# A change to a kernel

A Trainium2 kernel in raw Bass. Each change is traced through the code before it is run; then its result is given, and at the end why.

## The inputs

From the reference program:

~~~python
D_MODEL = 2048
BATCH = 1
SEQ = 256
DEPTH = 1
MEM_LEN = 256
A_HEADS = 6
A_HEAD_DIM = 128
A_KV_RANK = 256
IDX_HEADS = 16
IDX_DIM = 64
TOPK_MAX = 256
Q_BLOCK = 128
B_HEADS = 12
B_KV_HEADS = 2
B_HEAD_DIM = 64
WINDOW = 128
BAND_BLOCK = 128
C_HEADS = 4
C_HEAD_DIM = 128
NUM_BUCKETS = 32
MAX_DISTANCE = 128
EPS = 1e-6
A_WIDTH = A_HEADS * A_HEAD_DIM
B_WIDTH = B_HEADS * B_HEAD_DIM
B_KV_WIDTH = B_KV_HEADS * B_HEAD_DIM
C_WIDTH = C_HEADS * C_HEAD_DIM
N_BRANCH = 3
IN_SIZES = (A_WIDTH, A_KV_RANK, IDX_HEADS * IDX_DIM, IDX_DIM, IDX_HEADS, A_WIDTH,
            B_WIDTH, B_KV_WIDTH, B_KV_WIDTH, B_WIDTH,
            C_WIDTH, C_WIDTH,
            N_BRANCH * D_MODEL)
IN_COLS = sum(IN_SIZES)
N_META = 16
POOL_WIDTH = D_MODEL // 2
POOL_WINDOWS = (2, 4, 8, 16)
N_POOL_GROUPS = len(POOL_WINDOWS)
POOL_GROUP_DIM = POOL_WIDTH // N_POOL_GROUPS
CONV_WIDTH = D_MODEL // 2
CONV_KERNEL = 31
D_FF = 4 * D_MODEL
IN_COLS_2 = POOL_WIDTH + 2 * CONV_WIDTH + 2 * D_MODEL
def setup_inputs(seed=0):
    out = dict(first_inputs(seed))
    for name, value in second_inputs(seed + 1).items():
        if name != "x":
            out[name + "_2"] = value
    return out
def setup_inputs(seed=0):
    import zlib
    import numpy as np
    out = dict(_drawn_inputs(seed))
    spreads = {}
    factors = {'norm_g': 2.907,
     'kv_norm_g': 8.0,
     'idx_k_ln_g': 4.277,
     'idx_k_ln_b': 7.786,
     'q_norm_a': 8.0,
     'k_norm_a': 8.0,
     'q_norm_b': 8.0,
     'k_norm_b': 8.0,
     'sinks_b': 200.0,
     'mem_norm_g': 8.0,
     'q_norm_c': 8.0,
     'k_norm_c': 8.0,
     'gate_bias': 8.0,
     'b_dw_2': 200.0,
     'conv_ln_b_2': 200.0,
     'meta_2': 6.211,
     'g_pre_mix_2': 8.0,
     'pool_scale_2': 8.0,
     'conv_ln_g_2': 64.0,
     'g_post_mix_2': 8.0,
     'g_pre_mlp_2': 8.0,
     'g_post_mlp_2': 8.0}
    for name, (base, spread) in spreads.items():
        noise = np.random.default_rng([zlib.crc32(name.encode()), seed]).standard_normal(out[name].shape)
        drawn = base * np.exp(spread * noise) if base else spread * noise
        out[name] = __import__('jax').numpy.asarray(drawn.astype(out[name].dtype))
    for name, factor in factors.items():
        out[name] = (out[name] * factor).astype(out[name].dtype)
    return out
~~~

## The kernel

This version passes the check below. Parts that the changes do not touch are left out, as marked.

~~~python
import math
from contextlib import ExitStack
import numpy as np
import concourse.bass as bass
from concourse import mybir
F32 = mybir.dt.float32
F32R = mybir.dt.float32r
ALU = mybir.AluOpType
ACT = mybir.ActivationFunctionType
AX = mybir.AxisListType.X
P = 128
D = 2048
KT = D // P
# ... lines 14 to 16 left out
A_HEADS, B_HEADS, C_HEADS = 6, 12, 4
# ... lines 18 to 20 left out
BUCKETS, MAX_DISTANCE = 32, 128
KV_RANK = 256
A_W, B_W, C_W = 768, 768, 512
# ... lines 24 to 28 left out
TAKEN = -3.0e38
GROUP = 256
ROW = 512
SLAB = 4
STAGES = 8
PAIRS = 4
A_CKV, I_Q, I_K = 768, 1024, 2048
A_GATE = 2128
MIX = 5712
# ... lines 38 to 45 stand in the diff
COL, _at = {}, 0
for _name, _n in ROWS0 + ROWS1 + [(n, 1) for n in HALF_ROWS] + [("w_dw_2", DW_ROWS)]:
    COL[_name] = _at
    _at += _n
N0 = sum(n for _, n in ROWS0)
N1 = sum(n for _, n in ROWS1) + len(HALF_ROWS)
PARAM_GROUPS = [(0, N0), (N0, N1), (N0 + N1, DW_ROWS // 2), (N0 + N1 + DW_ROWS // 2, DW_ROWS // 2)]
PARAMS = _at
POOL_ORDER = (3, 2, 1, 0)
POOL_WINDOWS = (2, 4, 8, 16)
KB = 1024
def bucket_starts():
    n = np.arange(T, dtype=np.int32)
    exact = BUCKETS // 2
    nf = np.maximum(n, 1).astype(np.float32)
    large = exact + (np.log(nf / np.float32(exact)) / np.float32(math.log(MAX_DISTANCE / exact))
                     * np.float32(BUCKETS - exact)).astype(np.int32)
    b = np.where(n < exact, n, np.minimum(large, BUCKETS - 1))
    return [int(np.argmax(b == k)) for k in range(BUCKETS)] + [T]
# ... lines 65 to 90 left out
class Part:
    def __init__(self, w, col0, slabs, rhs, ready=None, width=None, cols=GROUP, stride=GROUP, row0=0, rows=None, fine=False):
        self.w, self.col0, self.slabs, self.rhs, self.width, self.cols, self.stride, self.row0 = w, col0, slabs, rhs, width, cols, stride, row0
        self.ready, self.rows, self.by_rows, self.fine = ready, rows, cols == ROW, fine
# ... lines 95 to 109 left out
def build(nc, A, out):
    ctx = ExitStack()
    with ctx:
# ... lines 113 to 124 left out
        params = at("params", 64, [P, PARAMS])
        ident = at("ident", 66, [P, P])
        ones = at("ones", 66.5, [P, P])
# ... lines 128 to 134 left out
        Z = 85
        hT = at("hT", Z, [P, KT, 2, T], F32R)
        late = at("late", Z + 32, [P, 26, T])
        mem_pair = at("mem_pair", Z + 32, [P, KT, 2, T], F32R)
        bkv = at("bkv", Z + 58, [P, 2, 2 * P])
        mem_in = at("mem_in", Z + 64, [P, 2, D])
        x_in = at("x_in", Z + 80, [P, 2, D])
        prow = at("prow", Z + 97, [P, 4, P])
        relb = at("relb", Z + 99, [BUCKETS, A_HEADS + B_HEADS])
        relT = at("relT", Z + 99.5, [A_HEADS + B_HEADS, BUCKETS])
# ... lines 145 to 168 left out
        rs = at("rs", 75.5, [P, 76])
# ... lines 170 to 200 left out
        aux = ctx.enter_context(nc.psum_tensor("aux", [P, 4, 512], F32))
        NB = A_HEADS + B_HEADS
        bias_dram = nc.dram_tensor("bias_rows", [NB, 2 * T], F32, kind="Internal")
# ... lines 204 to 222 left out
        def s(name):
            if name not in S:
                S[name] = sem(name)
            return S[name]
        starts = bucket_starts()
        A = {n: (v[0] if v.shape[0] == 1 else v) for n, v in A.items()}
        def column(name, k=0):
            return params[:, COL[name] + k:COL[name] + k + 1]
        RS = {"x": 0, "mem": 2, "ik": 4, "ck": 6, "aq": 14, "ckv": 26, "ak": 28, "cq": 40, "bq": 48, "bk": 72}
# ... lines 232 to 239 left out
        HEADS = [("A", h) for h in range(A_HEADS)] + [("C", h) for h in range(C_HEADS)] + [("B", h) for h in range(B_HEADS)]
        HEAD_AT = {"late": {17 + 4 * h: h for h in range(6)},
                   "w_up_a": {4 + 4 * h: 6 + h for h in range(8)},
                   "w_up_c": {3 + 4 * h: 14 + h for h in range(8)}}
        META_AT = 4
        UP_B, HEADS_END = 11, 44
        MERGED_AT = {"w_up_b": {UP_B * r + 12: r for r in range(3)}, "w_o": {1: 3}}
        RESIDUAL_AT = {"w_o": {8 * r + 9: r for r in range(3)}, "glu_in": {0: 3}}
        SQUARES_AT = {"w_o": {8 * r + 8: r for r in range(3)}, "glu_in": {0: 3}}
# ... lines 249 to 254 stand in the diff
            return table.get(n - lag)
        def head_cols(kind, t):
            if kind == "C":
                return t * T, (t + 1) * T
            return (0, P) if t == 0 else (P, 3 * P)
        def logits_of(n):
            a, b = (lg, ptb) if HEADS[n][0] == "A" else (lg_bc, ptb_bc)
            width = 4 * P if HEADS[n][0] == "C" else 3 * P
            return a[:, n % 2, 0:width], b[:, n % 2, 0:width], width
# ... lines 264 to 269 left out
        class Tokens:
            def __init__(self, pair, first):
                self.pair, self.first = pair, first
            def __getitem__(self, at):
                _, k, half, cols = at
                return self.pair[:, k, half, self.first + cols.start:self.first + cols.stop]
        def by_rows(w, col0, slabs, lhs, ready=None):
            return Part(w, col0, slabs, None, ready, cols=ROW, stride=ROW, rows=lhs)
        u_rows = Tokens(uT, META)
        jobs = {}
        order = [
            ("mem_kv", Job(2, [by_rows(A["w_mem_kv"], 0, [2] * 8, mem_pair, ("pair_ready", 0))], 2)),
            ("ikw", Job(1, [Part(A["w_in"], I_K, full, rhs_of(hT), ("pair_ready", 8), cols=P)], 2)),
# ... lines 283 to 288 left out
        for w, b, slabs, before in (("w_up_a", 0, 3, 0), ("w_up_c", 2, 2, 3), ("w_up_b", 1, 3, 5)):
# ... lines 290 to 304 left out
        for q in range(4):
            order.append((f"w_up{q}", Job(8, [Part(A["w_up_2"], q * D, full, rhs_of(u2), ("pair_ready", 24), fine=q == 0)], 2)))
            order.append((f"w_down{q}", Job(4, [Part(A["w_down_2"], 0, [2] * 8, None, ("f_ready", 8 * q), cols=ROW, stride=ROW, row0=q * KT, rows=f_pair)], 2, LAST if q == 3 else 0)))
# ... lines 308 to 313 left out
        def load_slab(sp, job, i, u, idx):
# ... lines 315 to 318 left out
            sp.wait_ge(split_done, n + 1)
            sp.sem_inc(issued, 1)
            rows = slice((p.row0 + k) * P, (p.row0 + k + kt) * P)
            src = p.w[rows, bass.ds(p.col0 + step * p.stride, p.cols)] if p.stride else p.w[POOL_ORDER[step], :, :]
            sp.dma_start((stage_rows if p.by_rows else stage)[:, slot, 0:kt, 0:p.cols], src.rearrange("(k p) n -> p k n", p=P)).then_inc(landed[slot], 16)
        def round_high(act, job, i, u, idx):
# ... lines 325 to 330 left out
            act.activation(high[:, pr, 0:kt, 0:p.cols], src[:, slot, 0:kt, 0:p.cols], ACT.Copy).then_inc(high_done, 1)
        def subtract_low(dve, job, i, u, idx):
# ... lines 333 to 337 left out
            dve.tensor_tensor(low[:, pr, 0:kt, 0:p.cols], src[:, slot, 0:kt, 0:p.cols],
                              high[:, pr, 0:kt, 0:p.cols].bitcast(F32), ALU.subtract).then_inc(split_done, 1)
# ... lines 340 to 367 left out
        def by_tile(pe, job, i, u):
            pieces = list(enumerate(job.pieces))[-job.by_tile:]
            for t in range(2):
                for idx, (p, part, k0, kt, _) in pieces:
# ... lines 372 to 379 left out
                    bk = acc[:, 2 * bank + t, 0:p.cols]
                    for k in range(kt):
                        final = k0 + k == sum(p.slabs) - 1
                        high, low = high_rows[:, pr, k, 0:p.cols], low_rows[:, pr, k, 0:p.cols]
# ... lines 384 to 391 left out
        def multiply(pe, job, i, u, beside=None):
            for idx, (p, part, k0, kt, last) in enumerate(job.pieces):
# ... lines 394 to 407 left out
                for k in range(kt if p.rows else 0):
                    first, final = k0 + k == 0, last and k == kt - 1
                    high, low = (v[:, pr, k, 0:p.cols] for v in ((high_rows, low_rows) if p.by_rows else (w_high, w_low)))
                    for t in range(2):
                        bk = acc[:, 2 * bank + t, 0:p.cols]
# ... lines 413 to 416 left out
                for ks, j in [(range(a, min(a + (2 if halved else kt), kt)), j) for a in range(0, kt, 2 if halved else kt)
                              for j in range(0 if p.rows else p.cols // P)]:
# ... lines 419 to 453 left out
        def _(sp):
# ... lines 455 to 457 left out
            def load_rows(group, members, name_of_sem):
                at_row = 0
                for name, n in members:
                    sp.dma_start(prow[at_row:at_row + n, group, :], rows(name)).then_inc(s(name_of_sem), 16)
                    at_row += n
                return at_row
            def other_params():
                at_row = load_rows(1, ROWS1, "params_in")
                for name in HALF_ROWS:
                    for half in range(2):
                        sp.dma_start(prow[at_row:at_row + 1, 1, half * 64:half * 64 + 64], A[name].rearrange("(a n) -> a n", a=1)).then_inc(s("params_in"), 16)
                    at_row += 1
                taps = A["w_dw_2"].rearrange("t (c n) -> (t c) n", n=P)
                for half in range(2):
# ... lines 472 to 492 stand in the diff
            for e in range(8):
                t, r = e // 4, e % 4
                sp.wait_ge(s("rows_ready"), e + 1)
                sp.dma_start(out[0, t * P:(t + 1) * P, r * ROW:(r + 1) * ROW], y_rows[:, t, r * ROW:(r + 1) * ROW]).then_inc(s("stored"), 16)
            sp.wait_ge(s("stored"), 16 * 8)
        @block.gpsimd
        def _(pool):
            link = Chain(pool, pool_link)
            link(pool.memset(ones[:], 1.0))
            link(pool.memset(ident[:], 0.0))
            link(pool.affine_select(out=ident[:], in_=ident[:], compare_op=ALU.not_equal, fill=1.0, base=0,
# ... lines 504 to 508 left out
            pool.sem_inc(s("consts"), 1)
# ... lines 510 to 513 left out
            pool.dma_start(toep[:], bass.AP(bias_dram, 0, [[1, P], [2 * T, NB], [1, T]])).then_inc(s("toep_in"), 16)
# ... lines 515 to 519 left out
            pool.wait_ge(s("flip_copied"), NB // 2)
            pool.affine_select(out=toep[:], in_=toep[:], compare_op=ALU.is_ge, fill=NEG, base=P,
                               pattern=[[0, NB], [-1, T]], channel_multiplier=1).then_inc(s("toep_masked"), 1)
            pool.wait_ge(s("toep_masked"), 1)
            tb = toep[:, A_HEADS:NB, :]
# ... lines 525 to 543 left out
            def load_bias(n):
# ... lines 545 to 549 left out
                cols = slice(branch * D + r * ROW, branch * D + (r + 1) * ROW)
                pool.dma_start(bias_ring[:, n % 2, :], A["gate_bias"][cols].partition_broadcast(P)).then_inc(s(f"bias_in{n % 2}"), 16)
# ... lines 552 to 584 left out
            pool.dma_start(gain_rows[:], A["g_post_mlp_2"].partition_broadcast(P)).then_inc(s("gain_in"), 16)
            pool.wait_ge(s("gain_in"), 16)
            for e in range(6):
                r, t = e // 2, e % 2
                v = y_rows[:, t, r * ROW:(r + 1) * ROW]
                pool.wait_ge(s("row_squared"), e + 1)
                pool.tensor_tensor(v, v, gain_rows[:, r * ROW:(r + 1) * ROW], ALU.mult).then_inc(s("y_scaled"), 1)
        @block.scalar
        def _(act):
# ... lines 594 to 602 stand in the diff
                act.activation(r, r, ACT.Sqrt).then_inc(s("chain_root"), 1)
            def chain_root(c):
                a, b = CHAINS[c]
                act.wait_ge(s("chain_var"), c + 1)
                act.activation(rs[:, a:b], rs[:, a:b], ACT.Sqrt).then_inc(s("chain_root"), 1)
            def high_unit(pair, gain, q, first):
                act.wait_ge(s("turned_pe"), first + q + 1)
                for a in range(2):
                    k = 2 * q + a
# ... lines 612 to 621 stand in the diff
                act.wait_ge(acc_free, 2 + group)
                for t in range(2):
                    act.activation(dst[:, t, :], banks[:, t, :], ACT.Copy, scale=rs_col("mem", t)).then_inc(s("mem_rows"), 1)
# ... lines 625 to 647 stand in the diff
                if n == 13:
                    chain_root(1)
                if n == 14:
                    mem_evacuate(0, mk_rows)
                if n == 15:
                    mem_evacuate(1, mv_rows)
            rounding("mem_kv", beside=beside_mem)
            rounding("ikw")
            def square_steps(name, n):
# ... lines 657 to 692 left out
            def head_steps(name, n):
# ... lines 694 to 701 left out
                if h is not None:
# ... lines 703 to 706 left out
                    for t in range(2):
                        lo, hi = head_cols(kind, t)
                        if kind == "C":
                            act.activation(l[:, lo:hi], aux[:, 0, lo:hi], ACT.Exp, bias=negmax[:, b, t:t + 1], scale=rs_col("cq", t * C_HEADS + c),
                                           accum_out=denom[:, b, t:t + 1]).then_inc(s("exps"), 1)
                            continue
                        act.activation(l[:, lo:hi], l[:, lo:hi], ACT.Exp, bias=negmax[:, b, t:t + 1],
# ... lines 714 to 720 left out
            def beside_early(n):
# ... lines 722 to 735 left out
                if n == 17:
                    for a in range(2):
                        act.activation(ckv_pair[:, a, 0, :], early[:, E_CKV + a, :], ACT.Copy, scale=column("kv_norm_g", a)).then_inc(s("ckv_high"), 1)
# ... lines 739 to 741 left out
            def kv_body(i, u, part):
# ... lines 743 to 748 left out
                for t in range(2):
                    act.activation(kv_rows[:, t, r * ROW:(r + 1) * ROW], banks[:, t, :], ACT.Copy, scale=rs_col("ckv", t)).then_inc(s("kv_rows"), 1)
# ... lines 751 to 764 left out
            def beside_late(name):
                def steps(n):
# ... lines 767 to 773 left out
                    if 0 <= n - FLIP_AT < NB // 2:
# ... lines 775 to 865 left out
            def residual_high(name, n):
                r = RESIDUAL_AT[name].get(n)
                if r is not None:
                    for q in (2 * r, 2 * r + 1):
                        high_scaled(uT, q, 2 + q % 2, META, "g_pre_mix_2", "h1_turned", "u_high")
# ... lines 871 to 875 left out
            def beside_values(n):
                residual_squares("glu_in", n)
                residual_high("glu_in", n)
                if n == 1:
                    act.wait_ge(s("chain_var"), 7)
                    act.activation(rs_1, rs_1, ACT.Sqrt).then_inc(s("chain_root"), 1)
# ... lines 882 to 896 left out
            def layer_norm_steps(n):
# ... lines 898 to 908 left out
                if 0 <= q < 4:
                    act.wait_ge(s("conv_scaled"), q + 1)
                    for k in (2 * q, 2 * q + 1):
                        act.activation(square[:, q % 2, (k % 2) * T:(k % 2 + 1) * T], conv[:, k, :], ACT.Sigmoid,
                                       bias=column("conv_ln_b_2", k), scale=column("conv_ln_g_2", k)).then_inc(s("conv_sig"), 1)
                        act.wait_ge(s("conv_sig"), k + 1)
                        act.activation(conv[:, k, :], conv[:, k, :], ACT.Identity,
                                       bias=column("conv_ln_b_2", k), scale=column("conv_ln_g_2", k)).then_inc(s("conv_affine"), 1)
# ... lines 917 to 926 left out
            def gate_b_body(i, u, part):
                r = 4 * i + u
                banks, group = group_done(act, jobs["conv_gates"], i, u, part)
                if part == 1:
                    for a in range(2):
                        k = 2 * POOL_ORDER[r] + a
                        act.activation(y_pair[:, k, 0, :], banks[:, a, 0:T], ACT.Copy, scale=column("pool_scale_2", k)).then_inc(s("y_high"), 1)
# ... lines 934 to 967 left out
            def last_mixed(n):
# ... lines 969 to 978 left out
                act.activation(rs_2[:, t:t + 1], rs_2[:, t:t + 1], ACT.Sqrt).then_inc(s("chain_root"), 1)
            def beside_wo_2(n):
                mix_high("w_o_2", n)
                if n == 20:
                    act.activation(warm, ones[:, 0:1], ACT.Sqrt)
            stream(act, round_high, "w_o_2", mixed_body, beside=beside_wo_2, lead=last_mixed)
            for q in range(8):
                high_scaled(u2, q, q % 4, 0, "g_pre_mlp_2", "h2_turned", "u2_high")
# ... lines 987 to 993 left out
            def last_down(i, u, part):
                r = 2 * i + u
                for t in range(2):
# ... lines 997 to 1002 left out
                    if r == 3:
                        act.wait_ge(s("chain_var"), 11 + t)
                        act.activation(out_rs[:, t:t + 1], out_rs[:, t:t + 1], ACT.Sqrt).then_inc(s("chain_root"), 1)
# ... lines 1006 to 1009 left out
        def _(pe):
            def products(name, beside=None):
                job = jobs[name]
                if beside:
                    for step in range(job.steps):
                        multiply(pe, job, step // job.unroll, step % job.unroll, beside)
                    return
                repeat(pe, job.steps, job.unroll, lambda i, u: multiply(pe, job, i, u))
# ... lines 1018 to 1024 stand in the diff
                for a in range(2):
                    k = 2 * q + a
# ... lines 1027 to 1053 stand in the diff
            def sum_steps(name, n):
                i = stages(SQUARE_AT[name], n, 1)
                if i is None:
                    return
                kind, r = SQUARED[i]
                pe.wait_ge(s("squared"), i + 1)
                if i == 1:
                    pe.wait_ge(s("ik_ready"), 1)
                if i == 5:
                    pe.wait_ge(s("chain_done"), 4)
                base = SUMS[kind]
                for t in range(2):
                    for a in range(1 if kind == "ik" else 2):
                        v = square[:, i % 2, a * T + t * P:a * T + (t + 1) * P]
                        if kind == "ik":
                            mm = pe.matmul(aux[:, 1, base + t:base + t + 1], v[0:IDX_DIM, :], ones[0:IDX_DIM, 0:1], start=True, stop=True)
                        elif kind == "ckv":
                            mm = pe.matmul(aux[:, 1, base + t:base + t + 1], v, ones[:, 0:1], start=(a == 0), stop=(a == 1))
# ... lines 1072 to 1074 left out
                        else:
                            c = base + t * (A_HEADS if kind == "aq" else C_HEADS) + 2 * r + a
                            mm = pe.matmul(aux[:, 1, c:c + 1], v, ones[:, 0:1], start=True, stop=True)
                mm.then_inc(s("summed"), 1)
            def turn_keys(rows, bank, p, done):
                for a in range(2):
                    h = 2 * p + a
                    for t in range(2):
                        mm = pe.transpose(aux[:, bank, (2 * a + t) * P:(2 * a + t + 1) * P], rows[:, t, h * P:(h + 1) * P], ident[:])
# ... lines 1084 to 1095 left out
            def beside_early(n):
                if n == 0:
# ... lines 1098 to 1100 left out
                    for t in range(2):
                        mm = pe.transpose(aux[:, 2, t * P:(t + 1) * P], ikw[:, t * P:(t + 1) * P], ident[:])
                    mm.then_inc(s("iw_turned"), 1)
                sum_steps("early", n)
                if n == 4:
                    pe.wait_ge(s("ik_diag"), 2)
                    for t in range(2):
                        mm = pe.matmul(aux[:, 1, t * P:(t + 1) * P], ones[:], k_diag[:, t, :], start=True, stop=True)
# ... lines 1109 to 1117 left out
            def head_logits(h):
# ... lines 1119 to 1135 left out
                for t in range(2):
                    lo, hi = head_cols(kind, t)
                    mm = pe.matmul(aux[:, 0, lo:hi], q[:, t * P:(t + 1) * P], k[:, 0:hi - lo], start=True, stop=True)
                mm.then_inc(s("qk"), 1)
            def turn_probs(h):
# ... lines 1141 to 1144 left out
                for c in range(w // P):
                    mm = pe.transpose(aux[:, 2, c * P:(c + 1) * P], l[:, c * P:(c + 1) * P], ident[:])
                mm.then_inc(s("probs_turned"), 1)
            def weigh_values(h):
# ... lines 1149 to 1154 left out
                if kind == "A":
                    v, lo, hi = kv_rows, A_W + c * P, A_W + (c + 1) * P
                elif kind == "C":
                    v, lo, hi = mv_rows, c * P, (c + 1) * P
                else:
                    v, lo, r = bkv, P + c // (B_HEADS // 2) * 64, (c % 2) * 64
                    hi = lo + 64
                    dst = aux[r:r + 64, 3, 0:T]
                if kind == "C":
                    for t in range(2):
                        for st in range(2):
                            at = (2 * t + st) * P
                            mm = pe.matmul(dst[:, t * P:(t + 1) * P], v[:, st, lo:hi], p[:, at:at + P], start=(st == 0), stop=(st == 1))
                else:
                    pe.matmul(dst[:, 0:P], v[:, 0, lo:hi], p[:, 0:P], start=True, stop=True)
                    pe.matmul(dst[:, P:T], v[:, 0, lo:hi], p[:, P:2 * P], start=True, stop=False)
                    mm = pe.matmul(dst[:, P:T], v[:, 1, lo:hi], p[:, 2 * P:3 * P], start=False, stop=True)
# ... lines 1172 to 1177 left out
            def beside_late(name):
                def steps(n):
# ... lines 1180 to 1182 left out
                    if 0 <= n - FLIP_AT < NB // 2:
# ... lines 1184 to 1191 left out
                    if n == 16:
                        pe.wait_ge(s("flip_copied"), NB // 2)
# ... lines 1194 to 1201 left out
                    if n == 54:
                        pe.wait_ge(s("bk_scaled"), 1)
                        pe.wait_ge(s("logits"), A_HEADS)
                        for t in range(2):
                            mm = pe.transpose(aux[:, 0, t * P:(t + 1) * P], bkv[:, t, 0:P], ident[:])
# ... lines 1207 to 1215 left out
            def turn_rows(rows, q, bank, done):
                for a in range(2):
                    k = 2 * q + a
                    for t in range(2):
                        mm = pe.transpose(aux[:, bank, (2 * a + t) * P:(2 * a + t + 1) * P], rows[:, t, k * P:(k + 1) * P], ident[:])
# ... lines 1221 to 1241 left out
            def beside_wo(n):
                merged_turn("w_o", n)
                if n == META_AT:
                    pe.wait_ge(s("meta_in"), 16)
                    pe.wait_ge(s("merged_ready"), 8)
                    for k in range(KT):
                        mm = pe.transpose(aux[:, 0, k * META:(k + 1) * META], meta_in[:, k * P:(k + 1) * P], ident[0:META, 0:META])
                    mm.then_inc(s("meta_turned"), 1)
                residual_turn("w_o", n)
            def beside_values(n):
                residual_turn("glu_in", n)
                if n == 2:
                    pe.wait_ge(s("diag"), 3)
                    pe.matmul(aux[:, 1, 0:META], ones[0:META, :], meta_diag[:], start=True, stop=True)
                    for t in range(2):
                        mm = pe.matmul(aux[:, 1, META + t * P:META + (t + 1) * P], ones[:], diag[:, t, :], start=True, stop=True)
# ... lines 1258 to 1264 left out
            def layer_norm_sums(n):
                if n == LN_SLAB:
                    pe.wait_ge(s("conv_done"), 1)
                    for k in range(8):
                        mm = pe.matmul(aux[:, 1, 0:T], ones[:], conv[:, k, :], start=(k == 0), stop=(k == 7))
                    mm.then_inc(s("conv_sum"), 1)
                r = n - LN_SLAB - 3
                if 0 <= r < 4:
                    pe.wait_ge(s("conv_sq"), r + 1)
                    for a in range(2):
                        mm = pe.matmul(aux[:, 0, 0:T], ones[:], square[:, r % 2, a * T:(a + 1) * T], start=(r == 0 and a == 0), stop=(r == 3 and a == 1))
# ... lines 1276 to 1288 left out
            def turn_tile(q, t):
                for a in range(2):
                    k = 2 * q + a
                    mm = pe.transpose(aux[:, q % 4, (2 * a + t) * P:(2 * a + t + 1) * P], h_rows[:, t, k * P:(k + 1) * P], ident[:])
# ... lines 1293 to 1302 left out
            for q in range(4):
                pe.wait_ge(s("h2_rows"), 4 + q // 2 + 1)
                turn_tile(q, 1).then_inc(s("h2_turned"), 1)
            for q in range(4):
                products(f"w_up{q}", (lambda n: turn_h2(2 + n) if n < 2 else None) if q == 0 else None)
                products(f"w_down{q}", (lambda n: None) if q == 3 else None)
        @block.vector
        def _(dve):
            link = Chain(dve, dve_link)
# ... lines 1312 to 1324 stand in the diff
                for b in range(eighth * BUCKETS // 8, (eighth + 1) * BUCKETS // 8):
                    lo = T - starts[b + 1]
                    hi = T - starts[b] if b else 2 * T
                    mm = dve.tensor_scalar(brow[:, lo:hi], zrow[:, lo:hi], relT[:, b:b + 1], None, ALU.add)
                if eighth < 7:
                    return
                mm.then_inc(s("bias_rows"), 1)
            def variance_of(r, src, inv_d, eps):
                dve.tensor_scalar(r, src, inv_d, eps, ALU.mult, ALU.add).then_inc(s("chain_var"), 1)
                dve.wait_ge(s("chain_root"), 8)
                link(dve.reciprocal(r, r))
            def chain_var(c, *parts):
                for kind, first, src, inv_d, eps in parts:
                    n = src.shape[-1]
                    link.put(dve.tensor_scalar(rs[:, RS[kind] + first:RS[kind] + first + n], src, inv_d, eps, ALU.mult, ALU.add))
                dve.wait_ge(dve_link, link.n)
                dve.sem_inc(s("chain_var"), 1)
            def chain_inverse(c):
                a, b = CHAINS[c]
                dve.wait_ge(s("chain_root"), c + 1)
                link(dve.reciprocal(rs[:, a:b], rs[:, a:b]))
# ... lines 1346 to 1348 left out
            def sums(kind, n):
                return aux[:, 1, SUMS[kind]:SUMS[kind] + n]
            def low_unit(pair, gain, q, first):
                dve.wait_ge(s("pair_high"), 2 * (first + q) + 2)
                for a in range(2):
                    k = 2 * q + a
                    link.put(dve.scalar_tensor_tensor(out=pair[:, k, 1, :], in0=aux[:, q % 4, a * T:(a + 1) * T], scalar=column(gain, k),
                                                      in1=pair[:, k, 0, :].bitcast(F32), op0=ALU.mult, op1=ALU.subtract))
# ... lines 1357 to 1364 stand in the diff
                job = jobs[name]
                def body(i, u, part):
                    banks, group = group_done(dve, job, i, u)
                    g = i * job.unroll + u
                    dve.wait_ge(acc_free, 2 + group)
# ... lines 1370 to 1393 stand in the diff
                    chain_var(1, ("mem", 0, own("mem", 2), 1.0 / D, EPS))
                if n == 13:
                    chain_inverse(1)
            splitting("mem_kv", None, beside=beside_mem)
            def ikw_body(i, u, part):
                banks, group = group_done(dve, jobs["ikw"], i, u)
                dve.wait_ge(acc_free, 2 + group)
                dve.tensor_reduce(ikw[:], banks[:, 0, :].rearrange("p (h t) -> p t h", h=2), AX, ALU.add).then_inc(acc_free, 1)
            splitting("ikw", ikw_body)
            def scale_heads(rows, width, kind, t, h, total):
                v = rows[:, t, h * width:(h + 1) * width]
                link.put(dve.tensor_scalar(v, v, rs_col(kind, t * total + h), None, ALU.mult))
            def index_steps(name, n):
# ... lines 1407 to 1409 left out
                for h in () if first is None else (first, first + 1):
# ... lines 1411 to 1413 left out
                    for t in range(2):
                        lo, hi = head_cols("A", t)
                        dve.scalar_tensor_tensor(out=score[:, lo:hi], in0=lg[:, h % 2, lo:hi], scalar=iw[:, t, h:h + 1], in1=score[:, lo:hi],
# ... lines 1417 to 1420 left out
            def topk_steps(n):
# ... lines 1422 to 1426 left out
                for t in range(2):
                    lo, hi = head_cols("A", t)
                    src = score if r == 0 else work
                    link(dve.max(top8[:, t, :], src[:, lo:hi]))
                    link(dve.match_replace(work[:, lo:hi], top8[:, t, :], src[:, lo:hi], TAKEN))
                if r == TOPK // 8 - 1:
                    dve.tensor_scalar(work[:], work[:], TAKEN / 2, NEG, ALU.is_gt, ALU.mult).then_inc(s("topk"), 1)
            def head_logits(h):
# ... lines 1435 to 1442 left out
                for t in range(2):
                    lo, hi = head_cols(kind, t)
                    if kind == "A":
                        link.put(dve.scalar_tensor_tensor(out=l[:, lo:hi], in0=aux[:, 0, lo:hi], scalar=rs_col("aq", t * A_HEADS + c),
                                                          in1=bias_mask[b][:, lo:hi], op0=ALU.mult, op1=ALU.add))
                    elif kind == "B":
                        link.put(dve.scalar_tensor_tensor(out=l[:, lo:hi], in0=aux[:, 0, lo:hi], scalar=rs_col("bq", t * B_HEADS + c),
                                                          in1=toep[:, A_HEADS + c, T - (hi - lo):T], op0=ALU.mult, op1=ALU.add))
                if kind != "C":
                    dve.wait_ge(dve_link, link.n)
                for t in range(2):
                    lo, hi = head_cols(kind, t)
                    src = aux[:, 0, lo:hi] if kind == "C" else l[:, lo:hi]
# ... lines 1456 to 1461 left out
                elif kind == "C":
                    by_token = rs[:, RS["cq"] + c:RS["cq"] + c + C_HEADS + 1:C_HEADS]
# ... lines 1464 to 1467 left out
            def scale_probs(h):
# ... lines 1469 to 1476 left out
                for t in range(2):
                    lo, hi = head_cols(kind, t)
                    link(dve.tensor_scalar(l[:, lo:hi], l[:, lo:hi], denom[:, b, t:t + 1], None, ALU.mult))
# ... lines 1480 to 1501 left out
            def beside_early(n):
# ... lines 1503 to 1514 left out
                if n == 3:
                    chain_inverse(2)
                    for t in range(2):
                        dve.tensor_scalar(k_diag[:, t, :], ident[:], rs_col("ik", t), None, ALU.mult).then_inc(s("ik_diag"), 1)
# ... lines 1519 to 1530 left out
                if n == 18:
                    dve.wait_ge(s("ckv_high"), 2)
                    for a in range(2):
                        link.put(dve.scalar_tensor_tensor(out=ckv_pair[:, a, 1, :], in0=early[:, E_CKV + a, :], scalar=column("kv_norm_g", a),
# ... lines 1535 to 1594 left out
            def gated_product(name, n0, beside):
                job = jobs[name]
                def body(i, u, part):
# ... lines 1598 to 1600 left out
                    cols = slice(r * ROW, (r + 1) * ROW)
# ... lines 1602 to 1611 left out
                    for t in range(2):
                        if n0 == 0:
                            dve.tensor_tensor(merged[:, t, cols], banks[:, t, :], gate[:, t, 0:ROW], ALU.mult).then_inc(s("gate_used"), 1)
# ... lines 1615 to 1622 left out
                    for t in range(2):
                        dve.tensor_tensor(merged[:, t, cols], merged[:, t, cols], gate[:, t, 0:ROW], ALU.add).then_inc(s("gate_used"), 1)
# ... lines 1625 to 1644 left out
            def wo_body(i, u, part):
                banks, _ = group_done(dve, jobs["w_o"], i, u)
                r = 2 * i + u
                cols = slice(r * ROW, (r + 1) * ROW)
                if r == 0:
                    dve.wait_ge(s("x_back"), 16)
                for t in range(2):
                    dve.tensor_tensor(h_rows[:, t, cols], banks[:, t, :], x_rows[:, t, cols], ALU.add).then_inc(s("h1_rows"), 1)
                dve.wait_ge(s("h1_rows"), 2 * r + 2)
                dve.sem_inc(acc_free, 1)
            def residual_low(name, n):
                r = RESIDUAL_AT[name].get(n if name == "glu_in" else n - 1)
                if r is not None:
                    for q in (2 * r, 2 * r + 1):
                        low_scaled(uT, q, 2 + q % 2, META, "g_pre_mix_2", "u_high", 16)
            def beside_wo(n):
                merged_low("w_o", n)
                if n == META_AT + 1:
                    dve.wait_ge(s("meta_turned"), 1)
                    dve.wait_ge(s("meta_squared"), 4)
                    g0 = COL["g_pre_mix_2"]
                    v = tmp[:, 0, 0:KT * META].rearrange("p (k t) -> p k t", k=KT)
                    link(dve.tensor_tensor(v, aux[:, 0, 0:KT * META].rearrange("p (k t) -> p k t", k=KT),
                                           params[:, g0:g0 + KT].unsqueeze(2).to_broadcast([P, KT, META]), ALU.mult))
# ... lines 1669 to 1672 left out
            def beside_values(n):
# ... lines 1674 to 1679 left out
                if n == 1:
# ... lines 1681 to 1683 left out
                    for t in range(2):
                        dve.tensor_scalar(diag[:, t, :], ident[:], rs_1[:, t:t + 1], None, ALU.mult).then_inc(s("diag"), 1)
                    dve.tensor_scalar(meta_diag[:], ident[0:META, 0:META], rs_1[0:META, 2:3], None, ALU.mult).then_inc(s("diag"), 1)
# ... lines 1687 to 1712 left out
            def conv_taps(count):
                for _ in range(count):
# ... lines 1715 to 1720 left out
                    if tap == 0:
                        if n % 2 == 0:
                            dve.wait_ge(s("glu_done"), pair + 1)
                        ins = dve.tensor_scalar(conv[:, k, :], glu[:, k, 0:T], w, column("b_dw_2", k), ALU.mult, ALU.add)
# ... lines 1725 to 1752 left out
            def grp_body(i, u, part):
# ... lines 1754 to 1758 left out
                for a in range(2):
                    k = 2 * POOL_ORDER[r] + a
                    link.put(dve.scalar_tensor_tensor(out=y_pair[:, k, 1, :], in0=banks[:, a, 0:T], scalar=column("pool_scale_2", k),
# ... lines 1762 to 1818 left out
            def conv_out_body(i, u, part):
                r = 4 * i + u
                banks, _ = group_done(dve, jobs["conv_out"], i, u)
                cols = slice(r * ROW, (r + 1) * ROW)
                dve.wait_ge(s("gate_b_sig"), 2 * r + 2)
                for t in range(2):
                    link.put(dve.tensor_tensor(gate_b[:, t, cols], banks[:, t, :], gate_b[:, t, cols], ALU.mult))
                dve.wait_ge(dve_link, link.n)
                dve.sem_inc(acc_free, 1)
                for t in range(2):
                    dve.tensor_tensor(m[:, t, cols], m[:, t, cols], gate_b[:, t, cols], ALU.add).then_inc(s("m_rows"), 1)
# ... lines 1830 to 1837 left out
            def gained(banks, r, t):
                cols = slice(r * ROW, (r + 1) * ROW)
                link.put(dve.tensor_tensor(mixed[:, t, cols], banks[:, t, :], mix_gain[:, cols], ALU.mult))
# ... lines 1841 to 1880 left out
            def low_h2(q):
                low_scaled(u2, q, q % 4, 0, "g_pre_mlp_2", "u2_high", 24)
# ... lines 1883 to 1896 left out
            def up_body(q):
                job = jobs[f"w_up{q}"]
                def body(i, u, part):
# ... lines 1900 to 1906 left out
                    hi, lo = f_pair[:, bass.ds(g * 2, 2), 0, :], f_pair[:, bass.ds(g * 2, 2), 1, :]
                    link(dve.tensor_copy(hi, v))
                    dve.tensor_tensor(lo, v, hi.bitcast(F32), ALU.subtract).then_inc(s("f_ready"), 1)
# ... lines 1910 to 1927 left out
            def last_down():
# ... lines 1929 to 1933 left out
                cols = slice(3 * ROW, 4 * ROW)
                for t in range(2):
# ... lines 1936 to 1939 left out
                    v = y_rows[:, t, cols]
                    dve.tensor_tensor(v, acc[:, 2 * bank + t, :], v, ALU.add).then_inc(s("down"), 1)
                    dve.wait_ge(s("down"), 24 + 7 + t)
                    link.put(dve.tensor_tensor(tmp[:, t, 0:ROW], v, gain_rows[:, cols], ALU.mult))
# ... lines 1944 to 1961 left out
_NAMES = ["x", "mem", "norm_g", "w_in", "kv_norm_g", "w_kv_up", "idx_k_ln_g", "idx_k_ln_b", "q_norm_a", "k_norm_a",
          "q_norm_b", "k_norm_b", "sinks_b", "mem_norm_g", "w_mem_kv", "q_norm_c", "k_norm_c", "w_up_a", "w_up_b",
          "w_up_c", "gate_bias", "w_o", "rel_bias", "meta_2", "g_pre_mix_2", "w_in_2", "w_pool_grp_2", "pool_scale_2",
          "w_pool_out_2", "w_dw_2", "b_dw_2", "conv_ln_g_2", "conv_ln_b_2", "w_conv_out_2", "w_o_2", "g_post_mix_2",
          "g_pre_mlp_2", "w_up_2", "w_down_2", "g_post_mlp_2"]
# ... lines 1967 to 1978 left out
~~~

## The check

Each version is built for the chip and then run in the instruction-level simulator with its race detector on. The run must end, and the outputs must be finite and agree with the reference within bounds. A version can fail by a data race, a semaphore race, a deadlock, NaN or inf, wrong values, a read of memory that it has not written, or a refusal by the build. The simulator fills memory that was never written with NaN and refuses most reads of bytes that still belong to an earlier tile.

## Change 1, to the kernel above

~~~diff
--- before.py
+++ after.py
@@ -38,8 +38,8 @@
 E_AQ, E_CKV, E_IQ = 0, 6, 8
 L_AGATE, L_BQ, L_BGATE, L_CQ, L_CGATE = 0, 6, 12, 18, 22
 B_KV_COL, B_GATE_COL, B_KV = 3664, 3920, 2
-ROWS0 = [("norm_g", 16), ("mem_norm_g", 16), ("g_pre_mix_2", 16), ("g_pre_mlp_2", 16)]
-ROWS1 = [("pool_scale_2", 8), ("b_dw_2", 8), ("conv_ln_g_2", 8), ("conv_ln_b_2", 8), ("kv_norm_g", 2),
+ROWS0 = [("mem_norm_g", 16)]
+ROWS1 = [("norm_g", 16), ("g_pre_mix_2", 16), ("g_pre_mlp_2", 16), ("pool_scale_2", 8), ("b_dw_2", 8), ("conv_ln_g_2", 8), ("conv_ln_b_2", 8), ("kv_norm_g", 2),
          ("q_norm_a", 1), ("k_norm_a", 1), ("q_norm_c", 1), ("k_norm_c", 1)]
 HALF_ROWS = ["q_norm_b", "k_norm_b", "idx_k_ln_g", "idx_k_ln_b"]
 DW_ROWS = TAPS * (CONV_W // P)
@@ -249,6 +249,8 @@
         MIXED_AT = {"conv_out": {4 * r + 5: r for r in range(3)}, "w_o_2": {1: 3}}
         SILU_AT = {48: 0, 50: 1, 52: 2}
         LATE = {"late": 0, "bkv": 24, "late2": 28}
+        def mem_units(n):
+            return (2, 3) if n == 0 else (n + 3,) if n < 5 else ()
         def rs_col(kind, i=0):
             return rs[:, RS[kind] + i:RS[kind] + i + 1]
         def stages(table, n, lag):
@@ -472,21 +474,18 @@
                     sp.dma_start(prow[0:DW_ROWS // 2, 2 + half, :], taps[half * DW_ROWS // 2:(half + 1) * DW_ROWS // 2, :]).then_inc(s("params_in"), 16)
                 sp.dma_start(relb[:], A["rel_bias"]).then_inc(s("params_in"), 16)
                 sp.dma_start(sinks, A["sinks_b"].partition_broadcast(P)).then_inc(s("sinks_in"), 16)
-            load_rows(0, ROWS0, "params0_in")
             x_of_rows = A["x"][0] if A["x"].shape[0] == 1 else A["x"]
             for name in names:
                 job = jobs[name]
                 if name == "mem_kv":
                     xr = x_of_rows
                     for n in range(2 * job.S):
-                        if n == 1:
-                            sp.wait_ge(s("mem_in1"), 16)
                         load_slab(sp, job, 0, n // job.S, n % job.S)
-                        if n == 2:
+                        if n == 4:
                             for c in range(4):
                                 cols = slice(c * 512, (c + 1) * 512)
                                 sp.dma_start(x_in[:, :, cols], xr[:, cols].rearrange("(t p) d -> p t d", p=P)).then_inc(s("x_in"), 16)
-                        if n == 4:
+                        if n == 9:
                             other_params()
                     continue
                 repeat(sp, job.steps, job.unroll, lambda i, u: [load_slab(sp, job, i, u, idx) for idx in range(job.S)])
@@ -594,9 +593,9 @@
             def rounding(name, body=None, beside=None):
                 stream(act, round_high, name, body, beside=beside)
             head_count = [0]
-            for c in range(4):
-                cols = slice(c * 512, (c + 1) * 512)
-                act.dma_start(mem_in[:, :, cols], A["mem"][:, cols].rearrange("(t p) d -> p t d", p=P)).then_inc(s(f"mem_in{c}"), 16)
+            act.dma_start(prow[0:N0, 0, :], A["mem_norm_g"].rearrange("(a n) -> a n", n=P)).then_inc(s("params0_in"), 16)
+            for c, lo, hi in ((0, 0, 256), (4, 256, 512), (1, 512, 1024), (2, 1024, 1536), (3, 1536, 2048)):
+                act.dma_start(mem_in[:, :, lo:hi], A["mem"][:, lo:hi].rearrange("(t p) d -> p t d", p=P)).then_inc(s(f"mem_in{c}"), 16)
             def root():
                 r = rstd[:, 0:T]
                 act.wait_ge(s("chain_var"), 8)
@@ -612,10 +611,14 @@
                     act.activation(pair[:, k, 0, :], aux[:, q % 4, a * T:(a + 1) * T], ACT.Copy, scale=column(gain, k)).then_inc(s("pair_high"), 1)
             def row_squares(src, kind, t, done):
                 act.activation(junk[:], src[:, t, :], ACT.Square, accum_out=sq[:, RS[kind] + t:RS[kind] + t + 1]).then_inc(s(done), 1)
-            act.wait_ge(s("params_copied"), 1)
+            act.wait_ge(s("consts"), 1)
+            act.activation(rs[:, 0:1], ones[:, 0:1], ACT.Sqrt)
             for q in range(4):
-                high_unit(mem_pair, "mem_norm_g", q, 0)
                 round_high(act, jobs["mem_kv"], 0, 0, q)
+                if q == 0:
+                    act.wait_ge(s("params_copied"), 1)
+                if q < 2:
+                    high_unit(mem_pair, "mem_norm_g", q, 0)
             def mem_evacuate(step, dst):
                 banks, group = group_done(act, jobs["mem_kv"], 0, step)
                 act.wait_ge(s("chain_done"), 2)
@@ -625,23 +628,25 @@
                 act.wait_ge(s("mem_rows"), 2 * step + 2)
                 act.sem_inc(acc_free, 1)
             def beside_mem(n):
-                if n < 4:
-                    high_unit(mem_pair, "mem_norm_g", 4 + n, 0)
-                if n in (4, 5):
-                    if n == 4:
+                for q in mem_units(n):
+                    high_unit(mem_pair, "mem_norm_g", q, 0)
+                if n in (3, 4):
+                    if n == 3:
                         act.wait_ge(s("x_in"), 64)
                     else:
                         act.wait_ge(s("input_squared"), 1)
-                    row_squares(x_in, "x", n - 4, "input_squared")
-                if n == 6:
+                    row_squares(x_in, "x", n - 3, "input_squared")
+                if n == 5:
                     chain_root(0)
                 if n in (7, 12):
                     act.wait_ge(s("input_squared"), 2)
                     if n == 12:
                         act.wait_ge(s("input_squared"), 3)
-                    for c in range(4):
+                    for c in range(5):
                         act.wait_ge(s(f"mem_in{c}"), 16)
                     row_squares(mem_in, "mem", 0 if n == 7 else 1, "input_squared")
+                if n == 8:
+                    act.wait_ge(s("params_copied"), 5)
                 if 8 <= n < 12:
                     for q in (2 * (n - 8), 2 * (n - 8) + 1):
                         high_unit(hT, "norm_g", q, 8)
@@ -1018,7 +1023,7 @@
             pe.sem_inc(used, PAIRS)
             pe.wait_ge(s("consts"), 1)
             pe.wait_ge(s("params0_in"), 16 * len(ROWS0))
-            pe.transpose(aux[:, 0, 0:N0], prow[0:N0, 0, :], ident[0:N0, 0:N0]).then_inc(s("params_turned"), 1)
+            pe.transpose(aux[:, 3, 0:N0], prow[0:N0, 0, :], ident[0:N0, 0:N0]).then_inc(s("params_turned"), 1)
             def turn_unit(src, q, first):
                 if q >= 4:
                     pe.wait_ge(s("pair_ready"), first + q - 3)
@@ -1027,27 +1032,28 @@
                     for t in range(2):
                         mm = pe.transpose(aux[:, q % 4, (2 * a + t) * P:(2 * a + t + 1) * P], src[:, t, k * P:(k + 1) * P], ident[:])
                 mm.then_inc(s("turned_pe"), 1)
-            pe.wait_ge(s("params_copied"), 1)
-            for q in range(4):
-                if q % 2 == 0:
-                    pe.wait_ge(s(f"mem_in{q // 2}"), 16)
+            for q in range(2):
+                pe.wait_ge(s(f"mem_in{4 * q}"), 16)
                 turn_unit(mem_in, q, 0)
             def beside_mem(n):
-                if n < 4:
-                    if n % 2 == 0:
-                        pe.wait_ge(s(f"mem_in{2 + n // 2}"), 16)
-                    turn_unit(mem_in, 4 + n, 0)
-                if n == 5:
+                for q in mem_units(n):
+                    if q == 3:
+                        pe.wait_ge(s("params_copied"), 1)
+                    if q % 2 == 0:
+                        pe.wait_ge(s(f"mem_in{q // 2}"), 16)
+                    turn_unit(mem_in, q, 0)
+                if n == 7:
                     pe.wait_ge(s("pair_ready"), 8)
                     pe.wait_ge(s("params_in"), 16 * (len(ROWS1) + 2 * len(HALF_ROWS) + 3))
                     for q, (c0, w) in enumerate(PARAM_GROUPS[1:]):
-                        pe.transpose(aux[:, 0, q * P:q * P + w], prow[0:w, 1 + q, :], ident[0:w, 0:w])
-                    pe.transpose(aux[0:NB, 0, 3 * P:3 * P + BUCKETS], relb[:], ident[0:BUCKETS, 0:BUCKETS]).then_inc(s("params_turned"), 1)
+                        pe.transpose(aux[:, 3, q * P:q * P + w], prow[0:w, 1 + q, :], ident[0:w, 0:w])
+                    pe.transpose(aux[0:NB, 3, 3 * P:3 * P + BUCKETS], relb[:], ident[0:BUCKETS, 0:BUCKETS]).then_inc(s("params_turned"), 1)
                 if 8 <= n < 12:
                     if n == 8:
                         pe.wait_ge(s("x_scaled"), 2)
-                        pe.wait_ge(s("params_copied"), 5)
                     for q in (2 * (n - 8), 2 * (n - 8) + 1):
+                        if q == 3:
+                            pe.wait_ge(s("params_copied"), 5)
                         turn_unit(x_in, q, 8)
             products("mem_kv", beside_mem)
             products("ikw")
@@ -1312,13 +1318,13 @@
             dve.sem_inc(split_done, STAGES)
             dve.sem_inc(acc_free, 2)
             dve.wait_ge(s("params_turned"), 1)
-            dve.tensor_copy(params[:, 0:N0], aux[:, 0, 0:N0]).then_inc(s("params_copied"), 1)
+            dve.tensor_copy(params[:, 0:N0], aux[:, 3, 0:N0]).then_inc(s("params_copied"), 1)
             dve.wait_ge(s("params_copied"), 1)
             def other_params():
                 dve.wait_ge(s("params_turned"), 2)
                 for q, (c0, n) in enumerate(PARAM_GROUPS[1:]):
-                    dve.tensor_copy(params[:, c0:c0 + n], aux[:, 0, q * P:q * P + n]).then_inc(s("params_copied"), 1)
-                dve.tensor_copy(relT[:], aux[0:NB, 0, 3 * P:3 * P + BUCKETS]).then_inc(s("params_copied"), 1)
+                    dve.tensor_copy(params[:, c0:c0 + n], aux[:, 3, q * P:q * P + n]).then_inc(s("params_copied"), 1)
+                dve.tensor_copy(relT[:], aux[0:NB, 3, 3 * P:3 * P + BUCKETS]).then_inc(s("params_copied"), 1)
                 dve.wait_ge(s("params_copied"), 5)
             def bias_rows(eighth):
                 dve.wait_ge(s("consts"), 1)
@@ -1357,8 +1363,9 @@
                 dve.wait_ge(dve_link, link.n)
                 dve.sem_inc(s("pair_ready"), 1)
             for q in range(4):
-                low_unit(mem_pair, "mem_norm_g", q, 0)
                 subtract_low(dve, jobs["mem_kv"], 0, 0, q)
+                if q < 2:
+                    low_unit(mem_pair, "mem_norm_g", q, 0)
             def splitting(name, body, links=0, beside=None):
                 stream(dve, subtract_low, name, body, link, links, beside)
             def fold_into(name, dst, tile0=0, done=None):
@@ -1370,24 +1377,24 @@
                     fold(dve, dst[:, bass.ds(tile0 + g * 2, 2), :], banks).then_inc(acc_free, 1)
                 return body
             def beside_mem(n):
-                if n < 4:
-                    low_unit(mem_pair, "mem_norm_g", 4 + n, 0)
+                for q in mem_units(n):
+                    low_unit(mem_pair, "mem_norm_g", q, 0)
                 if n == 5:
                     dve.wait_ge(s("input_squared"), 2)
                     chain_var(0, ("x", 0, own("x", 2), 1.0 / D, EPS))
-                if n in (6, 7):
-                    if n == 6:
+                if n in (5, 6):
+                    if n == 5:
                         chain_inverse(0)
-                    dve.tensor_scalar(x_in[:, n - 6, :], x_in[:, n - 6, :], rs_col("x", n - 6), None, ALU.mult).then_inc(s("x_scaled"), 1)
-                if n == 6:
+                    dve.tensor_scalar(x_in[:, n - 5, :], x_in[:, n - 5, :], rs_col("x", n - 5), None, ALU.mult).then_inc(s("x_scaled"), 1)
+                if n == 7:
                     other_params()
                     for i, (a, b) in enumerate((("q_norm_a", "k_norm_a"), ("q_norm_c", "k_norm_c"), ("q_norm_b", "k_norm_b"))):
                         link(dve.tensor_tensor(k_gain[:, i:i + 1], column(a), column(b), ALU.mult))
-                if n == 8:
+                if n == 12:
                     for half in range(2):
                         dve.tensor_scalar(center[:, half * 64:half * 64 + 64], ident[0:64, 0:64], 1.0 / IDX_DIM, None, ALU.subtract).then_inc(s("center"), 1)
-                if 9 <= n < 13:
-                    for q in (2 * (n - 9), 2 * (n - 9) + 1):
+                if 8 <= n < 12:
+                    for q in (2 * (n - 8), 2 * (n - 8) + 1):
                         low_unit(hT, "norm_g", q, 8)
                 if n == 12:
                     dve.wait_ge(s("input_squared"), 4)
~~~

### Trace

1. The diff, hunk by hunk:
   - Row lists: `ROWS0` shrinks to `mem_norm_g`; `norm_g`, `g_pre_mix_2` and `g_pre_mlp_2` move into `ROWS1`. This touches `COL`, `N0`, `N1`, `PARAM_GROUPS` and `prow`.
   - New helper `mem_units(n)`.
   - SP: group 0 load and the `mem_in1` wait go; the `x_in` loads move before step 4 finishes (n == 4) and `other_params` moves to n == 9.
   - ACT prologue: loads gain row group 0 and five mem pieces, with a new semaphore `mem_in4`; Sqrt is written to `rs[:, 0:1]`; rounding is interleaved with two units.
   - ACT `beside_mem`: units, x squares and root move; a `params_copied` wait of 5 is added.
   - PE: parameters go to `aux` bank 3; units and waits are rearranged.
   - DVE: copies read bank 3; subtractions are interleaved; x scaling is at 5 and 6, `other_params` at 7, hT low units at 8..11, `center` at 12.

2. Row arithmetic. N0 = 16. The new `ROWS1` sums to 48 + 32 + 2 + 4 = 86, and four half rows give N1 = 90. With `DW_ROWS` at 31*8 = 248, the groups are (0,16), (16,90), (106,124) and (230,124). Each width fits one 128-column slot of bank 3, and 90 rows fit the 128 partitions of `prow`. `relT` goes to columns 384..415, inside 512. `COL` is built by walking the same lists, so `COL["g_pre_mix_2"]` still names 16 adjacent columns.

3. Do the DMA counts match? PE waits `16 * len(ROWS0)` = 16, and ACT issues exactly one DMA with +16. For `params_in` PE waits 16*(12 + 8 + 3) = 368. The SP posts 12 row loads, 8 half rows, 2 tap blocks and `relb`: 23 DMAs, 368. These are full totals, so no partial sum can meet them. `mem_norm_g` has 2048 elements, giving `(a n)` = 16 by 128, as `prow[0:16, 0, :]` requires.

4. Do the mem pieces cover each unit's reads? Unit q reads columns 256q..256q+255. Unit 0 waits `mem_in0` (0..255) and unit 1 waits `mem_in{4 * q}` = `mem_in4` (256..511). Units 2 and 3 are covered by `mem_in1` (512..1023), 4 and 5 by `mem_in2`, 6 and 7 by `mem_in3`; odd units follow their even wait on PE. ACT's squares wait on all five (`range(5)`). The removed SP wait only held back SP's own loads behind it (slabs, `x_in` and `other_params`); SP reads nothing from `mem_in`.

5. Bank 3 and the first parameters. PE transposes into `aux[:, 3, 0:16]` and DVE copies it, raising `params_copied` to 1. Units 0, 1 and 2 write banks 0, 1 and 2. Could unit 3 overwrite bank 3 during the copy? `if q == 3: pe.wait_ge(s("params_copied"), 1)` precedes it. Reads by ACT of the gain wait for the same value.

6. Prologue cycles. ACT runs round 0, unit 0, round 1, unit 1, rounds 2 and 3. DVE runs subtract 0, low 0, subtract 1, low 1, subtracts 2 and 3. PE turns units 0 and 1 before `products`. `low_unit` 0 waits `pair_high` 2, and ACT's unit 0 waits `turned_pe` 1. Each wait points back to work already ahead on its queue. The split buffers have four free pairs from `pe.sem_inc(used, PAIRS)`.

7. Steps 0 to 4. `mem_units` gives (2,3), 4, 5, 6, 7, then nothing: all eight once with units 0 and 1. PE's unit 4 at step 1 waits `pair_ready` 1 from DVE's prologue; unit 5 waits 2. Units 6 and 7 wait 3 and 4, both from DVE step 0, which in turn needs only ACT and PE step 0. Slab n holds two k tiles, hence needs unit n; units now run at least two ahead. The `ready` wait in `multiply` is in left-out lines, so its exact threshold cannot be quoted; its piece data (`[2] * 8`, base 0) describes one unit per slab.

8. The Sqrt write into `rs[:, 0:1]`. It reads `ones` after `consts`. DVE later writes `rs[:, 0:2]` in `chain_var(0)`, so is that write-after-write ordered? The activation has no increment of its own. The same ACT queue later performs the x squares, each incrementing `input_squared` on completion, and DVE waits for 2 before `chain_var`. The Trainium skill's PSUM page states that the ScalarE queue is strict FIFO, and its note on engine-attached updates says they fire at completion. Those squares follow the Sqrt in that FIFO, with many activations between, so its value is replaced before `chain_root(0)` reads it.

9. The x chain. SP loads x after slab 4, and eight slab loads are free through the initial `STAGES` increment, so `x_in` 64 is reachable. ACT squares halves at 3 and 4, raising `input_squared` to 2. DVE step 5 waits 2 and raises `chain_var` to 1; ACT step 5 takes the root; DVE then inverts and scales half 0, and half 1 at step 6 by `n - 5`. Both `x_scaled` increments precede PE step 8. ACT's read of each half is finished before scaling, by the wait for 2. The wait inside DVE step 5 for ACT step 5 is no cycle, as ACT needs only the increment already made.

10. Other parameters. SP's slab 9 needs `split_done` 10, which is the initial 8 plus two prologue subtractions. PE step 7 therefore can get `params_in`. It first waits `pair_ready` 8, supplied by DVE step 4; this also shows bank 3's unit 7 has been read by both engines. DVE step 7 waits `params_turned` 2, copies three groups and `relT`, giving 1 + 3 + 1 = 5. `k_gain` follows the wait for 5.

11. Steps 8 to 11. PE units 0 and 1 write banks 0 and 1 while DVE may still copy bank 3: different banks. Unit 2 writes bank 2. Unit 3 waits `params_copied` 5 before bank 3. ACT waits 5 before reading `norm_g` from its new columns. DVE now does low units in the same step: step 8 needs `pair_high` 18 and 20, from ACT step 8, which needs `turned_pe` 9 and 10, from PE step 8. At step 10 PE needs `pair_ready` 9 and 10 (DVE step 8), at step 11 it needs 11 and 12 (DVE step 9). No ring closes. `hT` spans Z..Z+32 and `mem_in` starts at Z+64, so writing hT does not touch the mem rows that ACT still squares at step 12.

12. Step 12. `center` moves later; PE's whole printed `beside_mem` does not read it, and `ident` is ready because `params_turned` followed `consts`. Its consumer and allocation are in left-out lines. DVE then waits `input_squared` 4, supplied by ACT step 12, which waits only for 3. Step 13 root and inverse are unchanged.

13. Weighing. Counts, coverage, bank 3 reuse and cross-engine waits all close on printed lines. The riskiest new access is unit 3 of each group writing bank 3 beside the parameter copies; it is closed by `pe.wait_ge(s("params_copied"), 1)` and `pe.wait_ge(s("params_copied"), 5)`. What remains is the unseen `ready` threshold and the unseen consumer of `center`. The forecast is a pass.

Verdict before the run: it passes the check (chance of passing: 86 in 100).

### Result

The version passed the check. It also gave the right result on a Trainium2 chip.

## Why change 1 passed

A near version failed with a semaphore race:

~~~text
SemaphoreRace: PE (I-5851) waits for semaphore $153 mem_in0 >= 16, which can be met by Activation (I-2953) (incremented it to 16) and also by Activation (I-2954) (incremented it to 32): on hardware the wait may pass after either.
~~~

From that version to this one (the hunks that bear on the fault; 2 others are left out):

~~~diff
--- before.py
+++ after.py
@@ -595,5 +595,5 @@
             head_count = [0]
             act.dma_start(prow[0:N0, 0, :], A["mem_norm_g"].rearrange("(a n) -> a n", n=P)).then_inc(s("params0_in"), 16)
-            for c, lo, hi in ((0, 0, 256), (0, 256, 512), (1, 512, 1024), (2, 1024, 1536), (3, 1536, 2048)):
+            for c, lo, hi in ((0, 0, 256), (4, 256, 512), (1, 512, 1024), (2, 1024, 1536), (3, 1536, 2048)):
                 act.dma_start(mem_in[:, :, lo:hi], A["mem"][:, lo:hi].rearrange("(t p) d -> p t d", p=P)).then_inc(s(f"mem_in{c}"), 16)
             def root():
@@ -643,7 +643,9 @@
                     if n == 12:
                         act.wait_ge(s("input_squared"), 3)
-                    for c in range(4):
-                        act.wait_ge(s(f"mem_in{c}"), 16 if c else 32)
+                    for c in range(5):
+                        act.wait_ge(s(f"mem_in{c}"), 16)
                     row_squares(mem_in, "mem", 0 if n == 7 else 1, "input_squared")
+                if n == 8:
+                    act.wait_ge(s("params_copied"), 5)
                 if 8 <= n < 12:
                     for q in (2 * (n - 8), 2 * (n - 8) + 1):
@@ -1032,5 +1034,5 @@
                 mm.then_inc(s("turned_pe"), 1)
             for q in range(2):
-                pe.wait_ge(s("mem_in0"), 16 * (q + 1))
+                pe.wait_ge(s(f"mem_in{4 * q}"), 16)
                 turn_unit(mem_in, q, 0)
             def beside_mem(n):
~~~

The place most easily broken is the first 512 columns of `mem_in`, now loaded by two DMAs so that unit 0 can start on columns 0..255. Both are issued back to back with no wait between them. In the near version both incremented `mem_in0`, and PE waited `16 * (q + 1)`. Its message says the wait for 16 "can be met by Activation (I-2953)" and also by I-2954, which is the second load of that semaphore. The deciding rule is in the message and in the Trainium skill's page on DMA: two DMAs in flight sharing one semaphore can fill each other's count, because up to 16 engines finish independently. A wait for 16 could then pass before columns 0..255 had all landed, and the transpose would read stale bytes.

Here the second piece has `mem_in4`. PE waits `s(f"mem_in{4 * q}")` for 16, so each wait has one DMA behind it, and ACT waits on all of `range(5)` before its squares. The near diff also gives ACT its own wait for `params_copied` 5; the message does not name it, and its separate effect is not run.

The trace in hindsight. Step 4 decided it: one semaphore per piece, with `mem_in4` covering 256..511. It checked coverage but did not spell out why a shared semaphore would fail; step 3's "so no partial sum can meet them" gives the neighbouring rule for full totals.

One overstatement: step 7, "units now run at least two ahead". Once step n has done its units, they reach n + 3 for steps 0 to 4, so the lead is three; at step 5 it is two. No unit is left to add, so slab 6 has one unit ahead of it and slab 7 none. This is harmless, because all eight units are scheduled by step 4.

Step 7 rested on the left-out `ready` threshold, and step 12 on the unseen consumer of `center`; the pass settles both for the simulator, and the correct chip result supports them there.

To carry over. When one load is split so that a consumer can start on its first piece, check that each piece in flight that a reader waits for by itself has its own semaphore, and that every reader of the whole waits for all the pieces.
